# A change to a kernel

A Trainium2 kernel in Tile. Each change is traced through the code before it is run; then its result is given, and at the end why.

## The inputs

From the reference program:

~~~python
D_MODEL = 1024
BATCH = 1
SEQ = 512
DEPTH = 2
POOL_WIDTH = 256
POOL_GROUPS = 4
POOL_GROUP_DIM = POOL_WIDTH // POOL_GROUPS
POOL_WINDOWS = (2, 4, 8, 16)
ATTN_HEADS = 4
ATTN_QK_DIM = 64
ATTN_V_DIM = 2 * ATTN_QK_DIM
ATTN_QK_WIDTH = ATTN_HEADS * 2 * ATTN_QK_DIM
ATTN_WIDTH = ATTN_HEADS * ATTN_V_DIM
Q_BLOCK = 128
LRU_WIDTH = 256
LRU_BLOCKS = 4
LRU_BLOCK_DIM = LRU_WIDTH // LRU_BLOCKS
LRU_CONV_WIDTH = 4
LRU_C = 8.0
LRU_DIRECTIONS = 2
N_BRANCH = 3
D_FF = 2816
NORM_EPS = 1e-6
SUBLN_EPS = 1e-5
IN_SPLITS = (POOL_WIDTH, ATTN_QK_WIDTH, ATTN_QK_WIDTH, ATTN_WIDTH, LRU_WIDTH, LRU_WIDTH, N_BRANCH * D_MODEL)
IN_WIDTH = 256 + 512 + 512 + 512 + 256 + 256 + 3 * 1024
kernel_name = "hybrid_pool_diffattn_rglru_encoder"
_first_inputs = setup_inputs
_narrow_inputs = setup_inputs
~~~

The reference program's inputs, by name, type and shape:

~~~text
x: float32 [1, 512, 1024]
ffn1_norm: float32 [2, 1024]
ffn1_w_in: float32 [2, 1024, 5632]
ffn1_w_out: float32 [2, 2816, 1024]
mix_norm: float32 [2, 1024]
w_in: float32 [2, 1024, 5376]
pool_w: float32 [2, 4, 64, 64]
pool_scale: float32 [2, 256]
attn_lambda: float32 [2, 4, 64]
attn_subln: float32 [2, 128]
lru_conv_w: float32 [2, 4, 256]
lru_conv_b: float32 [2, 256]
lru_w_a: float32 [2, 2, 4, 64, 64]
lru_b_a: float32 [2, 2, 256]
lru_w_x: float32 [2, 2, 4, 64, 64]
lru_b_x: float32 [2, 2, 256]
lru_lambda: float32 [2, 2, 256]
w_branch_pool: float32 [2, 256, 1024]
w_branch_attn: float32 [2, 512, 1024]
w_branch_lru: float32 [2, 256, 1024]
merge_bias: float32 [2, 3, 1024]
w_out: float32 [2, 1024, 1024]
ffn2_norm: float32 [2, 1024]
ffn2_w_in: float32 [2, 1024, 5632]
ffn2_w_out: float32 [2, 2816, 1024]
final_norm: float32 [1024]
~~~

## The kernel

This version passes the check below.

~~~python
import math
from contextlib import ExitStack
import concourse.bass as bass
import concourse.tile as tile
from concourse import mybir
from concourse._compat import with_exitstack
F32 = mybir.dt.float32
F32R = mybir.dt.float32r
AF = mybir.ActivationFunctionType
ALU = mybir.AluOpType
ADD, SUB, MUL, MAX, MIN = ALU.add, ALU.subtract, ALU.mult, ALU.max, ALU.min
PSUM = bass.MemoryType.PSUM
DEPTH = 2
D = 1024
S = 512
KD = D // 128
DFF = 2816
KF = DFF // 128
NH = 4
EPS = 1e-6
SUB_EPS = 1e-5
WINDOWS = (2, 4, 8, 16)
LAM_INIT = [0.8 - 0.6 * math.exp(-0.3 * l) for l in range(DEPTH)]
SLOPES = [2.0 ** (-2.0 * (h + 1)) for h in range(NH)]
OFF_P, OFF_Q, OFF_K, OFF_V, OFF_LX, OFF_LG, OFF_G = 0, 256, 768, 1280, 1792, 2048, 2304
PCOLS = {}
NP = 0
for _name, _n in [
    ("g1", 8), ("gm", 8), ("g2", 8), ("mb", 24), ("ba", 4), ("bx", 4), ("lam", 4), ("ps", 2),
    ("sub", 1), ("cw", 8), ("cb", 2), ("lp", 4),
]:
    PCOLS[_name] = (NP, _n)
    NP += _n
NPAR = DEPTH * NP + 8
C_ID, C_ONE, C_DIST, C_EDGE, C_INVW, C_EPS = 0, 128, 256, 256 + 896, 256 + 896 + 32, 256 + 896 + 34
NCST = C_EPS + 2
SLOTS = 72
LOOK = 2
AHEAD = 2.0
class Block:
    def __init__(self, load):
        self.load = load
        self.raw = None
class Counted:
    def __init__(self, eng, fixed, rate):
        self.eng, self.fixed, self.rate, self.t = eng, fixed, rate, 0.0
    def __getattr__(self, name):
        fn = getattr(self.eng, name)
        def call(*args, **kw):
            o = kw["out"] if "out" in kw else args[0]
            n = 1
            for d in o.shape[1:]:
                n *= d
            rate = self.rate
            if name in ("tensor_copy", "tensor_scalar"):
                rate *= 0.5
            if name == "matmul" and kw["rhs"].dtype == F32:
                rate *= 4.0
            self.t += self.fixed + n * rate
            return fn(*args, **kw)
        return call
class Unit:
    def __init__(self, block, view, mm, after, nk=8, cost=5.2, shape=None):
        self.block = block
        self.view = view
        self.mm = mm
        self.after = after
        self.nk = nk
        self.cost = cost
        self.shape = shape or [8, 128]
        self.hi = self.lo = None
        self.late = 0
@with_exitstack
def trunk_kernel(ctx, tc, xT, pm, cst, bd, f1i, f1o, win, wbp, wba, wbl, wout, f2i, f2o, out):
    nc = tc.nc
    V, A, PE, SP = Counted(nc.vector, 0.075, 0.00104), Counted(nc.scalar, 0.14, 0.00083), Counted(nc.tensor, 0.0, 0.00042), nc.sync
    cp_ = ctx.enter_context(tc.tile_pool(name="const", bufs=1))
    sp = ctx.enter_context(tc.tile_pool(name="slots", bufs=SLOTS))
    rp = ctx.enter_context(tc.tile_pool(name="raw", bufs=3))
    wp = ctx.enter_context(tc.tile_pool(name="whl", bufs=3))
    dp = ctx.enter_context(tc.tile_pool(name="pad", bufs=2))
    mp = ctx.enter_context(tc.tile_pool(name="small", bufs=24))
    pp = ctx.enter_context(tc.tile_pool(name="psum", bufs=8, space=PSUM))
    def slot(dt=F32, name="s"):
        return sp.tile([128, S], dt, tag="s", name=name)
    def bank(name="ps"):
        return pp.tile([128, S], F32, tag="ps", name=name)
    def small(n=1):
        return mp.tile([128, 4], F32, tag="m", name="m")[:, 0:n]
    def f(t):
        return t.bitcast(F32)
    def hilo(src, name):
        hi, lo = slot(F32R, name + "h"), slot(F32R, name + "l")
        A.activation(out=hi, in_=src, func=AF.Copy)
        V.tensor_tensor(out=lo, in0=src, in1=f(hi), op=SUB)
        return hi, lo
    def mm3(acc, wh, wl, zh, zl, first, last):
        PE.matmul(acc, lhsT=wh, rhs=zh, start=first, stop=False)
        PE.matmul(acc, lhsT=wh, rhs=zl, start=False, stop=False)
        PE.matmul(acc, lhsT=wl, rhs=zh, start=False, stop=last)
    par = cp_.tile([128, NPAR], F32, tag="par", name="par")
    cs = cp_.tile([128, NCST], F32, tag="cst", name="cst")
    hmb = cp_.tile([128, DEPTH * 24], F32, tag="hmb", name="hmb")
    hab = cp_.tile([128, DEPTH * 8], F32, tag="hab", name="hab")
    sp4 = cp_.tile([128, DEPTH * 4], F32, tag="sp4", name="sp4")
    nlam = cp_.tile([128, DEPTH], F32, tag="nlam", name="nlam")
    subg = cp_.tile([128, DEPTH], F32, tag="subg", name="subg")
    ident = cs[:, C_ID:C_ID + 128]
    ones = cs[:, C_ONE:C_ONE + 128]
    def pc(l, name, i):
        o = l * NP + PCOLS[name][0] + i
        return par[:, o:o + 1]
    def pcs(l, name):
        o = l * NP + PCOLS[name][0]
        return par[:, o:o + PCOLS[name][1]]
    x = [None] * KD
    st = {}
    def z_chunk(m, gain):
        zh, zl = slot(F32R, "zh"), slot(F32R, "zl")
        A.activation(out=zh, in_=x[m], func=AF.Copy, scale=gain(m))
        V.scalar_tensor_tensor(out=zl, in0=x[m], scalar=gain(m), in1=f(zh), op0=MUL, op1=SUB)
        st["z"][m] = (zh, zl)
        sq_chunk(m)
    def sq_chunk(m):
        if m == 0:
            st["acc"] = slot(name="acc")
            A.activation(out=st["acc"], in_=x[m], func=AF.Square)
        else:
            q = slot(name="sq")
            A.activation(out=q, in_=x[m], func=AF.Square)
            V.tensor_tensor(out=st["acc"], in0=st["acc"], in1=q, op=ADD)
    def rsqrt_newton(y0, m):
        t, r = slot(name="nt"), slot(name="r")
        V.tensor_tensor(out=t, in0=y0, in1=y0, op=MUL)
        V.scalar_tensor_tensor(out=t, in0=t, scalar=-0.5, in1=m, op0=MUL, op1=MUL)
        V.scalar_tensor_tensor(out=r, in0=t, scalar=1.5, in1=y0, op0=ADD, op1=MUL)
        return r
    def inv_rms(acc, n, eps, col):
        ps = bank("nrm")
        PE.matmul(ps, lhsT=ones, rhs=acc, start=True, stop=True)
        y0, m = slot(name="y0"), slot(name="m")
        A.activation(out=y0, in_=ps, func=AF.Abs_reciprocal_sqrt, scale=1.0 / n, bias=cs[:, C_EPS + col:C_EPS + col + 1])
        V.tensor_scalar(out=m, in0=ps, scalar1=1.0 / n, scalar2=eps, op0=MUL, op1=ADD)
        return rsqrt_newton(y0, m)
    def norm_R():
        st["R"] = inv_rms(st.pop("acc"), D, EPS, 0)
    units = []
    hooks = {}
    def add_hook(i, fn):
        hooks.setdefault(i, []).append(fn)
    def blk(pieces):
        def load(raw):
            for dst, src in pieces:
                SP.dma_start(out=dst(raw), in_=src)
        return Block(load)
    def cols_block(w, c0, n=256):
        return blk([(
            lambda raw: raw[:, 0:8 * n].rearrange("p (k f) -> p k f", f=n),
            w[:, c0:c0 + n].rearrange("(k p) f -> p k f", p=128),
        )])
    def col_view(s, n=256, k=8, c=128):
        return lambda raw: raw[:, 0:k * n].rearrange("p (k f) -> p k f", f=n)[:, :, s * c:(s + 1) * c]
    def zmm(get_bank, nk=KD, src="z"):
        def mm(u, k0, k1):
            if k0 == 0:
                get_bank(True)
            acc = get_bank(False)
            for k in range(k0, k1):
                zh, zl = st[src][k]
                mm3(acc, u.hi[:, k * 128:(k + 1) * 128], u.lo[:, k * 128:(k + 1) * 128], zh, zl, k == 0, k == nk - 1)
        return mm
    def new_bank_fn(box):
        def g(make):
            if make:
                box["ps"] = bank()
            return box["ps"]
        return g
    def ffn(l, wi, wo, next_gain, last):
        h = [None] * KF
        def pair(j, bg, bu, s):
            box, bx2 = {}, {}
            def after_gate():
                g, th = slot(name="g"), slot(name="th")
                V.tensor_tensor(out=g, in0=box["ps"], in1=st["R"], op=MUL)
                A.activation(out=th, in_=g, func=AF.Tanh, scale=0.5)
                V.scalar_tensor_tensor(out=g, in0=th, scalar=1.0, in1=g, op0=ADD, op1=MUL)
                V.tensor_tensor(out=g, in0=g, in1=st["R"], op=MUL)
                box["g"] = g
            def after_up():
                g = box["g"]
                V.tensor_tensor(out=g, in0=bx2["ps"], in1=g, op=MUL)
                h[j] = hilo(g, "h")
            units.append(Unit(bg, col_view(s), zmm(new_bank_fn(box)), after_gate))
            units.append(Unit(bu, col_view(s), zmm(new_bank_fn(bx2)), after_up))
        for jj in range(KF // 2):
            bg, bu = cols_block(wi, jj * 256), cols_block(wi, DFF + jj * 256)
            pair(2 * jj, bg, bu, 0)
            pair(2 * jj + 1, bg, bu, 1)
        kbs = [(0, 8), (8, 15), (15, KF)]
        for cg in range(4):
            blocks = []
            for k0, k1 in kbs:
                blocks.append(blk([(
                    lambda raw, n=k1 - k0: raw[:, 0:n * 256].rearrange("p (k f) -> p k f", f=256),
                    wo[k0 * 128:k1 * 128, cg * 256:(cg + 1) * 256].rearrange("(k p) f -> p k f", p=128),
                )]))
            boxes = [{}, {}]
            order = [(b, s) for b in range(3) for s in range(2)] if cg < 3 else [(b, s) for s in range(2) for b in range(3)]
            for b, s in order:
                k0, k1 = kbs[b]
                def mm(u, a0, a1, k0=k0, k1=k1, box=boxes[s]):
                    if k0 == 0:
                        box["ps"] = bank()
                    for k in range(k0, k1):
                        o = (k - k0) * 128
                        mm3(box["ps"], u.hi[:, o:o + 128], u.lo[:, o:o + 128], h[k][0], h[k][1], k == 0, k == KF - 1)
                def after(m=2 * cg + s, box=boxes[s], fin=b == 2):
                    if not fin:
                        return
                    if m == 0:
                        st["z"] = [None] * KD
                    V.scalar_tensor_tensor(out=x[m], in0=box["ps"], scalar=0.25, in1=x[m], op0=MUL, op1=ADD)
                    if last:
                        sq_chunk(m)
                    else:
                        z_chunk(m, next_gain)
                n = k1 - k0
                units.append(Unit(blocks[b], col_view(s, 256, n), mm, after, nk=n, cost=0.65 * n, shape=[n, 128]))
    def mixer(l, side):
        g = {}
        proj = lambda off, n=256: cols_block(win[l], off, n)
        def tile128(block, s, after):
            box = {}
            units.append(Unit(block, col_view(s), zmm(new_bank_fn(box)), lambda: after(box["ps"])))
        lx, xf = [None] * 2, [None] * 2
        lru = {}
        def after_lx(c):
            def fn(ps):
                lx[c] = slot(name="lx")
                V.tensor_tensor(out=lx[c], in0=ps, in1=st["R"], op=MUL)
                if c == 1:
                    side.add("lru", lru_steps())
            return fn
        def conv(c):
            t = slot(name="xf")
            A.activation(out=t, in_=lx[c], func=AF.Identity, scale=pc(l, "cw", 2 * 2 + c), bias=pc(l, "cb", c))
            for j, (o0, o1, i0) in ((0, (2, S, 0)), (1, (1, S, 0)), (3, (0, S - 1, 1))):
                V.scalar_tensor_tensor(
                    out=t[:, o0:o1], in0=lx[c][:, i0:i0 + o1 - o0], scalar=pc(l, "cw", 2 * j + c), in1=t[:, o0:o1], op0=MUL, op1=ADD)
            xf[c] = t
            lx[c] = None
        def lru_gate(d, c):
            e = d * 2 + c
            r, i = bank("r"), bank("i")
            PE.matmul(r, lhsT=g["bd"][:, e * 128:(e + 1) * 128], rhs=xf[c], start=True, stop=True)
            PE.matmul(i, lhsT=g["bd"][:, (4 + e) * 128:(5 + e) * 128], rhs=xf[c], start=True, stop=True)
            th, a, t, ix = slot(name="thr"), slot(name="a"), slot(name="tl"), slot(name="ix")
            A.activation(out=th, in_=r, func=AF.Tanh, scale=0.5, bias=hab[:, l * 8 + e:l * 8 + e + 1])
            A.activation(out=ix, in_=i, func=AF.Tanh, scale=0.5, bias=hab[:, l * 8 + 4 + e:l * 8 + 5 + e])
            sc = sp4[:, l * 4 + e:l * 4 + e + 1]
            A.activation(out=a, in_=th, func=AF.Exp, scale=sc, bias=sc)
            A.activation(out=t, in_=th, func=AF.Tanh, scale=sc, bias=sc)
            A.activation(out=th, in_=a, func=AF.Square)
            V.scalar_tensor_tensor(out=ix, in0=ix, scalar=1.0, in1=xf[c], op0=ADD, op1=MUL)
            V.scalar_tensor_tensor(out=t, in0=th, scalar=1.0, in1=t, op0=ADD, op1=MUL)
            V.tensor_scalar(out=t, in0=t, scalar1=-1.0, scalar2=1e-26, op0=MUL, op1=MAX)
            lru[d, c] = (a, t, ix)
        def lru_root():
            for key in [k for k in lru if k[0] != "h"]:
                a, m, ix = lru[key]
                y0 = slot(name="y0")
                A.activation(out=y0, in_=m, func=AF.Abs_reciprocal_sqrt)
                lru[key] = (a, m, ix, y0)
        def lru_scan(d, c):
            a, m, ix, y0 = lru.pop((d, c))
            V.tensor_tensor(out=m, in0=m, in1=y0, op=MUL)
            V.tensor_tensor(out=y0, in0=m, in1=y0, op=MUL)
            V.tensor_scalar(out=y0, in0=y0, scalar1=-0.25, scalar2=0.75, op0=MUL, op1=ADD)
            V.tensor_tensor(out=m, in0=m, in1=y0, op=MUL)
            V.tensor_tensor(out=m, in0=m, in1=ix, op=MUL)
            hh = slot(name="hs")
            if d == 0:
                V.tensor_tensor_scan(out=hh, data0=a, data1=m, initial=0.0, op0=MUL, op1=ADD)
            else:
                V.tensor_tensor_scan(out=hh[:, ::-1], data0=a[:, ::-1], data1=m[:, ::-1], initial=0.0, op0=MUL, op1=ADD)
            lru["h", d, c] = hh
        def lru_out(c):
            hs = lru.pop(("h", 0, c))
            V.tensor_tensor(out=hs, in0=hs, in1=lru.pop(("h", 1, c)), op=ADD)
            V.scalar_tensor_tensor(out=hs, in0=hs, scalar=0.5, in1=g.pop(("gelu", c)), op0=MUL, op1=MUL)
            g["lru", c] = hilo(hs, "lr")
        def lru_steps():
            yield 2.2, lambda: conv(0)
            yield 2.2, lambda: conv(1)
            for c in range(2):
                for d in range(2):
                    yield 1.8, lambda d=d, c=c: lru_gate(d, c)
                yield 0.1, lru_root
                for d in range(2):
                    yield 3.6, lambda d=d, c=c: lru_scan(d, c)
            while ("gelu", 1) not in g:
                yield None, None
            for c in range(2):
                yield 2.0, lambda c=c: lru_out(c)
        def after_lg(c):
            def fn(ps):
                t, q = slot(name="lg"), slot(name="lq")
                V.tensor_tensor(out=t, in0=ps, in1=st["R"], op=MUL)
                A.activation(out=q, in_=t, func=AF.Square)
                k = math.sqrt(2.0 / math.pi)
                V.tensor_scalar(out=q, in0=q, scalar1=0.044715 * k, scalar2=k, op0=MUL, op1=ADD)
                V.tensor_tensor(out=q, in0=q, in1=t, op=MUL)
                A.activation(out=q, in_=q, func=AF.Tanh)
                V.scalar_tensor_tensor(out=t, in0=q, scalar=1.0, in1=t, op0=ADD, op1=MUL)
                g["gelu", c] = t
            return fn
        pads = {}
        def after_p(c):
            def fn(ps):
                P = dp.tile([128, 544], F32, tag="pad", name="pad")
                V.memset(P[:, 0:16], 0.0)
                V.memset(P[:, 528:544], 0.0)
                V.tensor_tensor(out=P[:, 16:528], in0=ps, in1=st["R"], op=MUL)
                pads[c] = P
                if c == 0:
                    side.add("pool", pool_steps())
            return fn
        def pool_win(c):
            P = pads.pop(c)
            W, o = dp.tile([128, 544], F32, tag="pad", name="padw"), slot(name="pw")
            tt = lambda out_, i0, i1: V.tensor_tensor(out=out_, in0=i0, in1=i1, op=ADD)
            if c == 0:
                tt(o[0:64], P[0:64, 15:527], P[0:64, 16:528])
                tt(W[64:128, 0:543], P[64:128, 0:543], P[64:128, 1:544])
                tt(o[64:128], W[64:128, 14:526], W[64:128, 16:528])
            else:
                tt(W[:, 0:543], P[:, 0:543], P[:, 1:544])
                tt(W[:, 0:541], W[:, 0:541], W[:, 2:543])
                tt(o[0:64], W[0:64, 12:524], W[0:64, 16:528])
                tt(W[64:128, 0:537], W[64:128, 0:537], W[64:128, 4:541])
                tt(o[64:128], W[64:128, 8:520], W[64:128, 16:528])
            e0 = C_EDGE + c * 16
            for t0, k in ((0, 0), (S - 8, 8)):
                V.tensor_tensor(out=o[:, t0:t0 + 8], in0=o[:, t0:t0 + 8], in1=cs[:, e0 + k:e0 + k + 8], op=MUL)
            V.scalar_tensor_tensor(out=o, in0=o, scalar=cs[:, C_INVW + c:C_INVW + c + 1], in1=P[:, 16:528], op0=MUL, op1=SUB)
            g["pw", c] = o
        def pool_mm(c):
            ps = bank("pool")
            PE.matmul(ps, lhsT=g["bd"][:, (8 + c) * 128:(9 + c) * 128], rhs=g.pop(("pw", c)), start=True, stop=True)
            hi, lo = slot(F32R, "ph"), slot(F32R, "pl")
            A.activation(out=hi, in_=ps, func=AF.Copy, scale=pc(l, "ps", c))
            V.scalar_tensor_tensor(out=lo, in0=ps, scalar=pc(l, "ps", c), in1=f(hi), op0=MUL, op1=SUB)
            g["pool", c] = (hi, lo)
        def pool_steps():
            for c in range(2):
                while c not in pads:
                    yield None, None
                yield 3.5, lambda c=c: pool_win(c)
            for c in range(2):
                yield 0.7, lambda c=c: pool_mm(c)
        vt, qk = [None] * 4, {}
        def v_rows(box):
            ps = bank("rt")
            for t in range(4):
                PE.transpose(ps[:, t * 128:(t + 1) * 128], st["R"][:, t * 128:(t + 1) * 128], ident)
            rc = small(4)
            V.tensor_copy(out=rc, in_=ps.rearrange("p (t c) -> p t c", c=128)[:, :, 0:1].rearrange("p t c -> p (t c)"))
            box["rc"] = rc
        def v_units():
            box = {}
            for q in range(2):
                b = blk([(
                    lambda raw: raw.rearrange("p (k f) -> p k f", f=512),
                    win[l][q * 512:(q + 1) * 512, OFF_V:OFF_V + 512].rearrange("(k p) f -> p k f", p=128),
                )])
                for s in range(2):
                    def mm(u, a0, a1, kk=q * 4 + s * 2):
                        if kk == 0:
                            box["ps"] = [bank("v") for _ in range(4)]
                        for t in range(4):
                            for k in (kk, kk + 1):
                                zh, zl = st["z"][k]
                                o = (k - kk) * 512
                                wh, wl = u.hi[:, o:o + 512], u.lo[:, o:o + 512]
                                th, tl = zh[:, t * 128:(t + 1) * 128], zl[:, t * 128:(t + 1) * 128]
                                acc = box["ps"][t]
                                PE.matmul(acc, lhsT=th, rhs=wh, start=k == 0, stop=False)
                                PE.matmul(acc, lhsT=th, rhs=wl, start=False, stop=False)
                                PE.matmul(acc, lhsT=tl, rhs=wh, start=False, stop=k == KD - 1)
                    def after(q=q, s=s):
                        if (q, s) == (0, 0):
                            v_rows(box)
                        if (q, s) != (1, 1):
                            return
                        for t in range(4):
                            hi, lo = slot(F32R, "vh"), slot(F32R, "vl")
                            rc = box["rc"][:, t:t + 1]
                            A.activation(out=hi, in_=box["ps"][t], func=AF.Copy, scale=rc)
                            V.scalar_tensor_tensor(out=lo, in0=box["ps"][t], scalar=rc, in1=f(hi), op0=MUL, op1=SUB)
                            vt[t] = (hi, lo)
                    units.append(Unit(
                        b, lambda raw, s=s: raw.rearrange("p (k f) -> p k f", f=512)[:, 2 * s:2 * s + 2, :],
                        mm, after, shape=[2, 512]))
        def after_q(h):
            def fn(ps):
                t = slot(name="q")
                V.scalar_tensor_tensor(out=t, in0=ps, scalar=-0.125 / SLOPES[h], in1=st["R"], op0=MUL, op1=MUL)
                qa = [slot(F32R, "qa0"), slot(F32R, "qa1")]
                for m in range(2):
                    a, b = slice(64 * m, 64 * m + 64), slice(64 - 64 * m, 128 - 64 * m)
                    A.activation(out=qa[m][a], in_=t[a], func=AF.Copy)
                    V.tensor_tensor(out=qa[m][b], in0=t[a], in1=f(qa[m])[a], op=SUB)
                qk["q", h] = qa
            return fn
        def after_k(h):
            def fn(ps):
                t = slot(name="k")
                V.tensor_tensor(out=t, in0=ps, in1=st["R"], op=MUL)
                kh = [slot(F32R, "kh0"), slot(F32R, "kh1")]
                kl = slot(F32R, "kl")
                for m in range(2):
                    a, b = slice(64 * m, 64 * m + 64), slice(64 - 64 * m, 128 - 64 * m)
                    A.activation(out=kh[m][a], in_=t[a], func=AF.Copy)
                    V.tensor_tensor(out=kl[a], in0=t[a], in1=f(kh[m])[a], op=SUB)
                    A.activation(out=kh[m][b], in_=t[a], func=AF.Copy)
                qk["k", h] = (kh, kl)
                if h == 0:
                    side.add("sc", score_steps())
                    side.add("av", av_steps())
            return fn
        wts = {}
        progress = {"t": -1}
        def score(h, qb):
            qa, (kh, kl) = qk["q", h], qk["k", h]
            ss = small(4)
            e = []
            for m in range(2):
                r = slice(64 * m, 64 * m + 64)
                ps = bank("sc")
                qs = slice(qb * 128, qb * 128 + 128)
                PE.matmul(ps, lhsT=qa[m][:, qs], rhs=kh[m], start=True, stop=False)
                PE.matmul(ps, lhsT=qa[m][r, qs], rhs=kl[r], start=False, stop=True)
                t = slot(name="e")
                c0 = C_DIST + 384 - 128 * qb
                V.tensor_tensor_reduce(
                    out=t, in0=ps, in1=cs[:, c0:c0 + S], op0=ADD, op1=MIN, scale=SLOPES[h], scalar=3.0e38, accum_out=ss[:, m:m + 1])
                A.activation(out=t, in_=t, func=AF.Exp, scale=-1.0, bias=ss[:, m:m + 1], accum_out=ss[:, 2 + m:3 + m])
                e.append(t)
            rs = small(2)
            V.reciprocal(rs, ss[:, 2:4])
            V.tensor_tensor(out=rs[:, 1:2], in0=rs[:, 1:2], in1=nlam[:, l:l + 1], op=MUL)
            A.activation(out=e[0], in_=e[0], func=AF.Copy, scale=rs[:, 0:1])
            V.scalar_tensor_tensor(out=e[0], in0=e[1], scalar=rs[:, 1:2], in1=e[0], op0=MUL, op1=ADD)
            wts[h, qb] = e[0]
            if qb == 3:
                del qk["q", h], qk["k", h]
        def score_steps():
            for h in range(NH):
                for qb in range(4):
                    while ("q", h) not in qk or ("k", h) not in qk or (h > 0 and qb >= 2 and progress["t"] < h - 1):
                        yield None, None
                    yield 2.3, lambda h=h, qb=qb: score(h, qb)
        wT, av = {}, {}
        def transp(h, kb):
            ps = bank("wT")
            for qb in range(4):
                PE.transpose(ps[:, qb * 128:(qb + 1) * 128], wts[h, qb][:, kb * 128:(kb + 1) * 128], ident)
            hi, lo = slot(F32R, "wh"), slot(F32R, "wl")
            A.activation(out=hi, in_=ps, func=AF.Copy)
            V.tensor_tensor(out=lo, in0=ps, in1=f(hi), op=SUB)
            wT[h, kb] = (hi, lo)
            if kb == 3:
                for qb in range(4):
                    del wts[h, qb]
                progress["t"] = h
        def avmm(h, kb):
            if kb == 0:
                av[h] = bank("av")
            vh, vl = vt[kb]
            wh, wl = wT.pop((h, kb))
            es = slice(h * 128, h * 128 + 128)
            mm3(av[h], vh[:, es], vl[:, es], wh, wl, kb == 0, kb == 3)
        def subln_sq(h):
            o, q = slot(name="o"), slot(name="oq")
            V.tensor_copy(out=o, in_=av.pop(h))
            A.activation(out=q, in_=o, func=AF.Square)
            g["o", h] = (o, q)
        def subln(h):
            o, q = g.pop(("o", h))
            r = inv_rms(q, 128, SUB_EPS, 1)
            V.scalar_tensor_tensor(out=o, in0=o, scalar=subg[:, l:l + 1], in1=r, op0=MUL, op1=MUL)
            g["attn", h] = hilo(o, "at")
        def av_steps():
            for h in range(NH):
                while (h, 3) not in wts:
                    yield None, None
                yield 1.2, lambda h=h: (transp(h, 0), transp(h, 1))
                yield 1.2, lambda h=h: (transp(h, 2), transp(h, 3), avmm(h, 0), avmm(h, 1))
                yield 0.6, lambda h=h: (avmm(h, 2), avmm(h, 3), subln_sq(h))
                yield 3.6, lambda h=h: subln(h)
        def after_gate(b, c):
            def fn(ps):
                t = slot(name="gt")
                V.tensor_tensor(out=t, in0=ps, in1=st["R"], op=MUL)
                o = l * 24 + b * 8 + c
                A.activation(out=t, in_=t, func=AF.Tanh, scale=0.5, bias=hmb[:, o:o + 1])
                g["gate", b, c] = t
            return fn
        def gates(b, cpair):
            block = proj(OFF_G + b * D + cpair * 256)
            for s in range(2):
                tile128(block, s, after_gate(b, cpair * 2 + s))
        def y02(cpair):
            cs0 = slice(cpair * 256, cpair * 256 + 256)
            b = blk([
                (lambda raw: raw[:, 0:512].rearrange("p (k f) -> p k f", f=256), wbp[l][:, cs0].rearrange("(k p) f -> p k f", p=128)),
                (lambda raw: raw[:, 512:1024].rearrange("p (k f) -> p k f", f=256), wbl[l][:, cs0].rearrange("(k p) f -> p k f", p=128)),
            ])
            box = {}
            def mm(u, a0, a1):
                while not all((n, c) in g for n in ("pool", "lru") for c in range(2)):
                    assert side.run(True)
                for s in range(2):
                    for bi, n in enumerate(("pool", "lru")):
                        ps = box[s, bi] = bank("y")
                        for k in range(2):
                            o = (bi * 2 + k) * 256 + s * 128
                            mm3(ps, u.hi[:, o:o + 128], u.lo[:, o:o + 128], *g[n, k], k == 0, k == 1)
                if cpair == 3:
                    for n in ("pool", "lru"):
                        for c in range(2):
                            del g[n, c]
            def after():
                for s in range(2):
                    c = cpair * 2 + s
                    t0, t2 = g.pop(("gate", 0, c)), g.pop(("gate", 2, c))
                    V.scalar_tensor_tensor(out=t0, in0=t0, scalar=1.0, in1=box[s, 0], op0=ADD, op1=MUL)
                    V.scalar_tensor_tensor(out=t2, in0=t2, scalar=1.0, in1=box[s, 1], op0=ADD, op1=MUL)
                    V.tensor_tensor(out=t0, in0=t0, in1=t2, op=ADD)
                    g["part", c] = t0
            units.append(Unit(b, lambda raw: raw[:, 0:1024].rearrange("p (k f) -> p k f", f=256), mm, after, shape=[4, 256]))
        def y1(cpair):
            b = blk([(
                lambda raw: raw[:, 0:1024].rearrange("p (k f) -> p k f", f=256),
                wba[l][:, cpair * 256:cpair * 256 + 256].rearrange("(k p) f -> p k f", p=128),
            )])
            box = {}
            def mm(u, a0, a1):
                while not all(("attn", h) in g for h in range(NH)):
                    assert side.run(True)
                for s in range(2):
                    ps = box[s] = bank("y1")
                    for k in range(4):
                        o = k * 256 + s * 128
                        mm3(ps, u.hi[:, o:o + 128], u.lo[:, o:o + 128], *g["attn", k], k == 0, k == 3)
                if cpair == 3:
                    for k in range(4):
                        del g["attn", k]
            def after():
                if cpair == 0:
                    st["mg"] = [None] * KD
                for s in range(2):
                    c = cpair * 2 + s
                    t, p = g.pop(("gate", 1, c)), g.pop(("part", c))
                    V.scalar_tensor_tensor(out=t, in0=t, scalar=1.0, in1=box[s], op0=ADD, op1=MUL)
                    V.tensor_tensor(out=t, in0=t, in1=p, op=ADD)
                    st["mg"][c] = hilo(t, "mg")
            units.append(Unit(b, lambda raw: raw[:, 0:1024].rearrange("p (k f) -> p k f", f=256), mm, after, shape=[4, 256]))
        def load_bd():
            g["bd"] = cp_.tile([128, 1280], F32, tag="bd", name="bd")
            SP.dma_start(out=g["bd"], in_=bd[l])
        n0 = len(units)
        b = proj(OFF_LX)
        for c in range(2):
            tile128(b, c, after_lx(c))
        add_hook(n0, load_bd)
        v_units()
        def qkheads(h0):
            bq, bk = proj(OFF_Q + h0 * 128), proj(OFF_K + h0 * 128)
            for s in range(2):
                tile128(bq, s, after_q(h0 + s))
            for s in range(2):
                tile128(bk, s, after_k(h0 + s))
        qkheads(0)
        b = proj(OFF_P)
        for c in range(2):
            tile128(b, c, after_p(c))
        b = proj(OFF_LG)
        for c in range(2):
            tile128(b, c, after_lg(c))
        gates(0, 0)
        gates(2, 0)
        gates(1, 0)
        gates(0, 1)
        gates(2, 1)
        qkheads(2)
        y02(0)
        gates(1, 1)
        gates(0, 2)
        gates(2, 2)
        y02(1)
        gates(1, 2)
        gates(0, 3)
        gates(2, 3)
        y02(2)
        gates(1, 3)
        y02(3)
        for cpair in range(4):
            y1(cpair)
        for cg in range(4):
            b = cols_block(wout[l], cg * 256)
            for s in range(2):
                box = {}
                def after(m=2 * cg + s, box=box):
                    if m == 0:
                        st["z"] = [None] * KD
                    V.scalar_tensor_tensor(out=x[m], in0=box["ps"], scalar=0.5, in1=x[m], op0=MUL, op1=ADD)
                    z_chunk(m, lambda mm_: pc(l, "g2", mm_))
                units.append(Unit(b, col_view(s), zmm(new_bank_fn(box), src="mg"), after))
    class Side:
        def __init__(self):
            self.threads = []
        def add(self, name, gen):
            self.threads.append([name, gen, None])
        def run(self, force=False):
            did = False
            low = PE.t - 6.0
            V.t, A.t = max(V.t, low), max(A.t, low)
            for t in list(self.threads):
                if t[2] is None:
                    t[2] = next(t[1], "end")
                    if t[2] == "end":
                        self.threads.remove(t)
                        continue
                    if t[2][1] is None:
                        t[2] = None
                        continue
                cost, fn = t[2]
                if not force and max(V.t, A.t) + cost > PE.t + AHEAD:
                    continue
                fn()
                did = True
                t[2] = None
            return did
    side = Side()
    def prologue():
        SP.dma_start(out=par, in_=pm)
        for m in range(KD):
            x[m] = slot(name="x")
        for m in range(2):
            SP.dma_start(out=x[m], in_=xT[m * 128:(m + 1) * 128, :])
    def prologue2():
        for m in range(2, KD):
            SP.dma_start(out=x[m], in_=xT[m * 128:(m + 1) * 128, :])
        SP.dma_start(out=cs, in_=cst)
    def prologue3():
        st["z"] = [None] * KD
        for m in range(KD):
            z_chunk(m, lambda mm_: pc(0, "g1", mm_))
    def derived():
        for l in range(DEPTH):
            V.tensor_scalar(out=hmb[:, l * 24:l * 24 + 24], in0=pcs(l, "mb"), scalar1=0.5, scalar2=None, op0=MUL)
            V.tensor_scalar(out=hab[:, l * 8:l * 8 + 4], in0=pcs(l, "ba"), scalar1=0.5, scalar2=None, op0=MUL)
            V.tensor_scalar(out=hab[:, l * 8 + 4:l * 8 + 8], in0=pcs(l, "bx"), scalar1=0.5, scalar2=None, op0=MUL)
            V.tensor_scalar(out=subg[:, l:l + 1], in0=pcs(l, "sub"), scalar1=1.0 - LAM_INIT[l], scalar2=None, op0=MUL)
            lam = pcs(l, "lam")
            w, q, s, p = small(4), small(4), small(4), small(4)
            A.activation(out=w, in_=lam, func=AF.Abs)
            A.activation(out=w, in_=w, func=AF.Exp, scale=-1.0)
            V.tensor_scalar(out=q, in0=w, scalar1=2.0, scalar2=None, op0=ADD)
            V.reciprocal(q, q)
            V.tensor_tensor(out=s, in0=w, in1=q, op=MUL)
            V.tensor_tensor(out=q, in0=s, in1=s, op=MUL)
            V.memset(p, 1.0 / 19.0)
            for n in (17, 15, 13, 11, 9, 7, 5, 3, 1):
                V.tensor_tensor(out=p, in0=p, in1=q, op=MUL)
                V.tensor_scalar(out=p, in0=p, scalar1=1.0 / n, scalar2=None, op0=ADD)
            V.tensor_tensor(out=p, in0=p, in1=s, op=MUL)
            V.tensor_scalar(out=w, in0=lam, scalar1=-1.0, scalar2=0.0, op0=MUL, op1=MAX)
            V.scalar_tensor_tensor(out=w, in0=p, scalar=2.0, in1=w, op0=MUL, op1=ADD)
            V.tensor_scalar(out=sp4[:, l * 4:l * 4 + 4], in0=w, scalar1=-4.0, scalar2=None, op0=MUL)
            lp = pcs(l, "lp")
            pr = small(2)
            V.tensor_tensor(out=pr[:, 0:1], in0=lp[:, 0:1], in1=lp[:, 1:2], op=MUL)
            V.tensor_tensor(out=pr[:, 1:2], in0=lp[:, 2:3], in1=lp[:, 3:4], op=MUL)
            ps = bank("lam")
            PE.matmul(ps[:, 0:2], lhsT=ones, rhs=pr, start=True, stop=True)
            e = small(2)
            A.activation(out=e, in_=ps[:, 0:2], func=AF.Exp)
            V.tensor_tensor(out=nlam[:, l:l + 1], in0=e[:, 1:2], in1=e[:, 0:1], op=SUB)
            V.tensor_scalar(out=nlam[:, l:l + 1], in0=nlam[:, l:l + 1], scalar1=-LAM_INIT[l], scalar2=None, op0=ADD)
    starts = {}
    def phase(fn, late):
        n = len(units)
        fn()
        for u in units[n:n + 2]:
            u.late = late
        starts[n] = late
    for l in range(DEPTH):
        phase(lambda: ffn(l, f1i[l], f1o[l], lambda m, l=l: pc(l, "gm", m), False), 1)
        n = len(units)
        mixer(l, side)
        for u in units[n:n + 2]:
            u.late = 1
        starts[n] = 1
        nw = len(units) - 8
        for u in units[nw:nw + 2]:
            u.late = 2
        last = l == DEPTH - 1
        phase(lambda: ffn(l, f2i[l], f2o[l], None if last else (lambda m, l=l: pc(l + 1, "g1", m)), last), 1)
    blocks = []
    for u in units:
        if not blocks or all(b is not u.block for b in blocks[-4:]):
            blocks.append(u.block)
    last_use = {}
    for i, u in enumerate(units):
        last_use[id(u.block)] = i
    state = {"dma": 0, "split": 0, "held": 0}
    def loads():
        while state["dma"] < len(blocks) and state["held"] < 3:
            b = blocks[state["dma"]]
            b.raw = rp.tile([128, 2048], F32, tag="raw", name="raw")
            b.load(b.raw)
            state["dma"] += 1
            state["held"] += 1
    def split(i):
        u = units[i]
        a, c = u.shape
        n = a * c
        u.hi = wp.tile([128, 1024], F32R, tag="wh", name="wh")
        u.lo = wp.tile([128, 1024], F32R, tag="wl", name="wl")
        src = u.view(u.block.raw)
        hi = u.hi[:, 0:n].rearrange("p (k f) -> p k f", f=c)
        lo = u.lo[:, 0:n].rearrange("p (k f) -> p k f", f=c)
        A.activation(out=hi, in_=src, func=AF.Copy)
        V.tensor_tensor(out=lo, in0=src, in1=f(hi), op=SUB)
        if last_use[id(u.block)] == i:
            u.block.raw = None
            state["held"] -= 1
            loads()
    def splits_to(i):
        while state["split"] < len(units) and state["split"] <= i:
            split(state["split"])
            state["split"] += 1
    def finish(i):
        u = units[i]
        u.after()
        u.hi = u.lo = None
        for fn in hooks.get(i, []):
            fn()
    with tc.manual_schedule():
        prologue()
        loads()
        prologue2()
        prologue3()
        i = 0
        while i < len(units):
            u = units[i]
            if u.late:
                w = units[i + 1]
                splits_to(i + 2)
                u.mm(u, 0, u.nk - u.late)
                if i in starts:
                    norm_R()
                w.mm(w, 0, w.nk - w.late)
                u.mm(u, u.nk - u.late, u.nk)
                w.mm(w, w.nk - w.late, w.nk)
                splits_to(i + 3)
                finish(i)
                finish(i + 1)
                i += 2
                if i == 2:
                    derived()
            else:
                splits_to(i + LOOK)
                u.mm(u, 0, u.nk)
                finish(i)
                side.run()
                i += 1
        r = inv_rms(st.pop("acc"), D, EPS, 0)
        for m in range(KD):
            o = DEPTH * NP + m
            V.scalar_tensor_tensor(out=x[m], in0=x[m], scalar=par[:, o:o + 1], in1=r, op0=MUL, op1=MUL)
            SP.dma_start(out=out[m * 128:(m + 1) * 128, :], in_=x[m])
_OUTS = [((1024, 512), "float32")]
def _constants():
    import numpy as np
    c = np.zeros((128, NCST), np.float32)
    c[:, C_ID:C_ID + 128] = np.eye(128, dtype=np.float32)
    c[:, C_ONE:C_ONE + 128] = 1.0
    c[:, C_DIST:C_DIST + 896] = np.abs(np.arange(128)[:, None] - (np.arange(896)[None, :] - 384))
    t = np.arange(S)
    for gr, w in enumerate(WINDOWS):
        count = np.minimum(t + w - w // 2, S) - np.maximum(t - w // 2, 0)
        ratio = w / count
        rows = slice((gr % 2) * 64, (gr % 2) * 64 + 64)
        e = C_EDGE + (gr // 2) * 16
        c[rows, e:e + 8] = ratio[:8]
        c[rows, e + 8:e + 16] = ratio[S - 8:]
        c[rows, C_INVW + gr // 2] = 1.0 / w
    c[:, C_EPS] = EPS
    c[:, C_EPS + 1] = SUB_EPS
    return c
def _columns(a):
    import numpy as np
    return np.ascontiguousarray(np.asarray(a).reshape(-1, 128).T)
def kernel(**inputs):
    import numpy as np
    import concourse.bacc as _bacc
    import concourse.tile as _tile
    from concourse import mybir as _mybir
    from concourse.bass_utils import run_bass_kernel_spmd as _run
    i = {k: np.asarray(v) for k, v in inputs.items()}
    xT = np.ascontiguousarray(i["x"][0].T)
    pm = np.zeros((128, NPAR), np.float32)
    bd = np.zeros((DEPTH, 128, 10, 128), np.float32)
    for l in range(DEPTH):
        cols = {
            "g1": _columns(i["ffn1_norm"][l]), "gm": _columns(i["mix_norm"][l]), "g2": _columns(i["ffn2_norm"][l]),
            "mb": _columns(i["merge_bias"][l]), "ba": _columns(i["lru_b_a"][l]), "bx": _columns(i["lru_b_x"][l]),
            "lam": _columns(i["lru_lambda"][l]), "ps": _columns(i["pool_scale"][l]), "sub": _columns(i["attn_subln"][l]),
            "cw": _columns(i["lru_conv_w"][l]), "cb": _columns(i["lru_conv_b"][l]),
        }
        for name, a in cols.items():
            o = l * NP + PCOLS[name][0]
            pm[:, o:o + a.shape[1]] = a
        o = l * NP + PCOLS["lp"][0]
        pm[0:64, o:o + 4] = i["attn_lambda"][l].T
        for s in range(2):
            r = slice(64 * s, 64 * s + 64)
            for c in range(2):
                for d in range(2):
                    bd[l, r, d * 2 + c, r] = i["lru_w_a"][l, d, 2 * c + s]
                    bd[l, r, 4 + d * 2 + c, r] = i["lru_w_x"][l, d, 2 * c + s]
                bd[l, r, 8 + c, r] = i["pool_w"][l, 2 * c + s]
    pm[:, DEPTH * NP:] = _columns(i["final_norm"])
    given = {
        "xT": xT, "pm": pm, "cst": _constants(), "bd": bd.reshape(DEPTH, 128, 1280),
        "f1i": i["ffn1_w_in"], "f1o": i["ffn1_w_out"], "win": i["w_in"], "wbp": i["w_branch_pool"],
        "wba": i["w_branch_attn"], "wbl": i["w_branch_lru"], "wout": i["w_out"],
        "f2i": i["ffn2_w_in"], "f2o": i["ffn2_w_out"],
    }
    nc = _bacc.Bacc("TRN2", target_bir_lowering=False, num_devices=1)
    arrays, args = {}, []
    for name, a in given.items():
        a = np.ascontiguousarray(a)
        arrays[f"in_{name}_dram"] = a
        args.append(nc.dram_tensor(f"in_{name}_dram", a.shape, _mybir.dt.from_np(a.dtype), kind="ExternalInput").ap())
    for n, (shape, dtype) in enumerate(_OUTS):
        dt = _mybir.dt.from_np(np.dtype(dtype))
        args.append(nc.dram_tensor(f"out_{n}_dram", shape, dt, kind="ExternalOutput").ap())
    with _tile.TileContext(nc) as tc:
        trunk_kernel(tc, *args)
    r = _run(nc, [arrays], core_ids=[0])
    got = r.results[0]["out_0_dram"]
    return np.ascontiguousarray(got.T).reshape(1, 512, 1024)
~~~

## The check

Each version is built for the chip and then run in the instruction-level simulator with its race detector on. The run must end, and the outputs must be finite and agree with the reference within bounds. A version can fail by a data race, a semaphore race, a deadlock, NaN or inf, wrong values, a read of memory that it has not written, or a refusal by the build. The simulator fills memory that was never written with NaN and refuses most reads of bytes that still belong to an earlier tile. Tile gives a tile its slot at its first write; tiles of one tag take their slots in the order in which the code first writes them, while other ready work may be reordered; a deadlock over slots is found when the kernel is built.

## Change 1, to the kernel above

~~~diff
--- before.py
+++ after.py
@@ -26,17 +26,19 @@
 PCOLS = {}
 NP = 0
 for _name, _n in [
-    ("g1", 8), ("gm", 8), ("g2", 8), ("mb", 24), ("ba", 4), ("bx", 4), ("lam", 4), ("ps", 2),
+    ("g1", 8), ("gm", 8), ("g2", 8), ("mb", 24), ("bab", 8), ("ps", 2),
     ("sub", 1), ("cw", 8), ("cb", 2), ("lp", 4),
 ]:
     PCOLS[_name] = (NP, _n)
     NP += _n
-NPAR = DEPTH * NP + 8
+LAM0 = DEPTH * NP
+FIN0 = LAM0 + DEPTH * 4
+NPAR = FIN0 + 8
 C_ID, C_ONE, C_DIST, C_EDGE, C_INVW, C_EPS = 0, 128, 256, 256 + 896, 256 + 896 + 32, 256 + 896 + 34
 NCST = C_EPS + 2
 SLOTS = 72
 LOOK = 2
-AHEAD = 2.0
+AHEAD = 4.0
 class Block:
     def __init__(self, load):
         self.load = load
@@ -86,7 +88,7 @@
     def bank(name="ps"):
         return pp.tile([128, S], F32, tag="ps", name=name)
     def small(n=1):
-        return mp.tile([128, 4], F32, tag="m", name="m")[:, 0:n]
+        return mp.tile([128, 8], F32, tag="m", name="m")[:, 0:n]
     def f(t):
         return t.bitcast(F32)
     def hilo(src, name):
@@ -139,6 +141,7 @@
         ps = bank("nrm")
         PE.matmul(ps, lhsT=ones, rhs=acc, start=True, stop=True)
         y0, m = slot(name="y0"), slot(name="m")
+        A.t += 2.6
         A.activation(out=y0, in_=ps, func=AF.Abs_reciprocal_sqrt, scale=1.0 / n, bias=cs[:, C_EPS + col:C_EPS + col + 1])
         V.tensor_scalar(out=m, in0=ps, scalar1=1.0 / n, scalar2=eps, op0=MUL, op1=ADD)
         return rsqrt_newton(y0, m)
@@ -266,6 +269,7 @@
             V.tensor_scalar(out=t, in0=t, scalar1=-1.0, scalar2=1e-26, op0=MUL, op1=MAX)
             lru[d, c] = (a, t, ix)
         def lru_root():
+            A.t += 2.6
             for key in [k for k in lru if k[0] != "h"]:
                 a, m, ix = lru[key]
                 y0 = slot(name="y0")
@@ -322,7 +326,8 @@
                 V.memset(P[:, 528:544], 0.0)
                 V.tensor_tensor(out=P[:, 16:528], in0=ps, in1=st["R"], op=MUL)
                 pads[c] = P
-                if c == 0:
+                pool_win(c)
+                if c == 1:
                     side.add("pool", pool_steps())
             return fn
         def pool_win(c):
@@ -352,10 +357,6 @@
             V.scalar_tensor_tensor(out=lo, in0=ps, scalar=pc(l, "ps", c), in1=f(hi), op0=MUL, op1=SUB)
             g["pool", c] = (hi, lo)
         def pool_steps():
-            for c in range(2):
-                while c not in pads:
-                    yield None, None
-                yield 3.5, lambda c=c: pool_win(c)
             for c in range(2):
                 yield 0.7, lambda c=c: pool_mm(c)
         vt, qk = [None] * 4, {}
@@ -620,13 +621,15 @@
     class Side:
         def __init__(self):
             self.threads = []
-        def add(self, name, gen):
-            self.threads.append([name, gen, None])
+            self.gap = 0
+        def add(self, name, gen, wait=1):
+            self.threads.append([name, gen, None, self.gap + wait])
         def run(self, force=False):
             did = False
-            low = PE.t - 6.0
-            V.t, A.t = max(V.t, low), max(A.t, low)
+            self.gap += 1
             for t in list(self.threads):
+                if t[3] >= self.gap and not force:
+                    continue
                 if t[2] is None:
                     t[2] = next(t[1], "end")
                     if t[2] == "end":
@@ -657,38 +660,52 @@
         st["z"] = [None] * KD
         for m in range(KD):
             z_chunk(m, lambda mm_: pc(0, "g1", mm_))
-    def derived():
-        for l in range(DEPTH):
-            V.tensor_scalar(out=hmb[:, l * 24:l * 24 + 24], in0=pcs(l, "mb"), scalar1=0.5, scalar2=None, op0=MUL)
-            V.tensor_scalar(out=hab[:, l * 8:l * 8 + 4], in0=pcs(l, "ba"), scalar1=0.5, scalar2=None, op0=MUL)
-            V.tensor_scalar(out=hab[:, l * 8 + 4:l * 8 + 8], in0=pcs(l, "bx"), scalar1=0.5, scalar2=None, op0=MUL)
-            V.tensor_scalar(out=subg[:, l:l + 1], in0=pcs(l, "sub"), scalar1=1.0 - LAM_INIT[l], scalar2=None, op0=MUL)
-            lam = pcs(l, "lam")
-            w, q, s, p = small(4), small(4), small(4), small(4)
+    def derived_steps():
+        def halves():
+            for l in range(DEPTH):
+                V.tensor_scalar(out=hmb[:, l * 24:l * 24 + 24], in0=pcs(l, "mb"), scalar1=0.5, scalar2=None, op0=MUL)
+                V.tensor_scalar(out=hab[:, l * 8:l * 8 + 8], in0=pcs(l, "bab"), scalar1=0.5, scalar2=None, op0=MUL)
+                V.tensor_scalar(out=subg[:, l:l + 1], in0=pcs(l, "sub"), scalar1=1.0 - LAM_INIT[l], scalar2=None, op0=MUL)
+        n = DEPTH * 4
+        lam = par[:, LAM0:LAM0 + n]
+        w, q, s, p = small(n), small(n), small(n), small(n)
+        def start():
             A.activation(out=w, in_=lam, func=AF.Abs)
             A.activation(out=w, in_=w, func=AF.Exp, scale=-1.0)
             V.tensor_scalar(out=q, in0=w, scalar1=2.0, scalar2=None, op0=ADD)
             V.reciprocal(q, q)
             V.tensor_tensor(out=s, in0=w, in1=q, op=MUL)
             V.tensor_tensor(out=q, in0=s, in1=s, op=MUL)
-            V.memset(p, 1.0 / 19.0)
-            for n in (17, 15, 13, 11, 9, 7, 5, 3, 1):
-                V.tensor_tensor(out=p, in0=p, in1=q, op=MUL)
-                V.tensor_scalar(out=p, in0=p, scalar1=1.0 / n, scalar2=None, op0=ADD)
-            V.tensor_tensor(out=p, in0=p, in1=s, op=MUL)
+            V.memset(p, 0.0)
+        def series(ns):
+            for k in ns:
+                V.scalar_tensor_tensor(out=p, in0=p, scalar=1.0 / k, in1=q, op0=ADD, op1=MUL)
+        def end():
+            V.scalar_tensor_tensor(out=p, in0=p, scalar=1.0, in1=s, op0=ADD, op1=MUL)
             V.tensor_scalar(out=w, in0=lam, scalar1=-1.0, scalar2=0.0, op0=MUL, op1=MAX)
             V.scalar_tensor_tensor(out=w, in0=p, scalar=2.0, in1=w, op0=MUL, op1=ADD)
-            V.tensor_scalar(out=sp4[:, l * 4:l * 4 + 4], in0=w, scalar1=-4.0, scalar2=None, op0=MUL)
-            lp = pcs(l, "lp")
-            pr = small(2)
-            V.tensor_tensor(out=pr[:, 0:1], in0=lp[:, 0:1], in1=lp[:, 1:2], op=MUL)
-            V.tensor_tensor(out=pr[:, 1:2], in0=lp[:, 2:3], in1=lp[:, 3:4], op=MUL)
+            V.tensor_scalar(out=sp4, in0=w, scalar1=-4.0, scalar2=None, op0=MUL)
+        pr = small(2 * DEPTH)
+        def lam_dot():
+            for l in range(DEPTH):
+                lp = pcs(l, "lp")
+                V.tensor_tensor(out=pr[:, 2 * l:2 * l + 1], in0=lp[:, 0:1], in1=lp[:, 1:2], op=MUL)
+                V.tensor_tensor(out=pr[:, 2 * l + 1:2 * l + 2], in0=lp[:, 2:3], in1=lp[:, 3:4], op=MUL)
+        def lam_sum():
             ps = bank("lam")
-            PE.matmul(ps[:, 0:2], lhsT=ones, rhs=pr, start=True, stop=True)
-            e = small(2)
-            A.activation(out=e, in_=ps[:, 0:2], func=AF.Exp)
-            V.tensor_tensor(out=nlam[:, l:l + 1], in0=e[:, 1:2], in1=e[:, 0:1], op=SUB)
-            V.tensor_scalar(out=nlam[:, l:l + 1], in0=nlam[:, l:l + 1], scalar1=-LAM_INIT[l], scalar2=None, op0=ADD)
+            PE.matmul(ps[:, 0:2 * DEPTH], lhsT=ones, rhs=pr, start=True, stop=True)
+            e = small(2 * DEPTH)
+            A.activation(out=e, in_=ps[:, 0:2 * DEPTH], func=AF.Exp)
+            for l in range(DEPTH):
+                V.tensor_tensor(out=nlam[:, l:l + 1], in0=e[:, 2 * l + 1:2 * l + 2], in1=e[:, 2 * l:2 * l + 1], op=SUB)
+                V.tensor_scalar(out=nlam[:, l:l + 1], in0=nlam[:, l:l + 1], scalar1=-LAM_INIT[l], scalar2=None, op0=ADD)
+        yield 0.5, halves
+        yield 0.8, start
+        yield 0.8, lambda: series((19, 17, 15, 13, 11))
+        yield 0.8, lambda: series((9, 7, 5, 3))
+        yield 0.8, end
+        yield 0.4, lam_dot
+        yield 0.4, lam_sum
     starts = {}
     def phase(fn, late):
         n = len(units)
@@ -744,6 +761,7 @@
             state["split"] += 1
     def finish(i):
         u = units[i]
+        V.t, A.t = max(V.t, PE.t), max(A.t, PE.t)
         u.after()
         u.hi = u.lo = None
         for fn in hooks.get(i, []):
@@ -770,7 +788,7 @@
                 finish(i + 1)
                 i += 2
                 if i == 2:
-                    derived()
+                    side.add("derived", derived_steps())
             else:
                 splits_to(i + LOOK)
                 u.mm(u, 0, u.nk)
@@ -779,7 +797,7 @@
                 i += 1
         r = inv_rms(st.pop("acc"), D, EPS, 0)
         for m in range(KD):
-            o = DEPTH * NP + m
+            o = FIN0 + m
             V.scalar_tensor_tensor(out=x[m], in0=x[m], scalar=par[:, o:o + 1], in1=r, op0=MUL, op1=MUL)
             SP.dma_start(out=out[m * 128:(m + 1) * 128, :], in_=x[m])
 _OUTS = [((1024, 512), "float32")]
@@ -817,13 +835,14 @@
     for l in range(DEPTH):
         cols = {
             "g1": _columns(i["ffn1_norm"][l]), "gm": _columns(i["mix_norm"][l]), "g2": _columns(i["ffn2_norm"][l]),
-            "mb": _columns(i["merge_bias"][l]), "ba": _columns(i["lru_b_a"][l]), "bx": _columns(i["lru_b_x"][l]),
-            "lam": _columns(i["lru_lambda"][l]), "ps": _columns(i["pool_scale"][l]), "sub": _columns(i["attn_subln"][l]),
+            "mb": _columns(i["merge_bias"][l]), "bab": np.concatenate([_columns(i["lru_b_a"][l]), _columns(i["lru_b_x"][l])], axis=1),
+            "ps": _columns(i["pool_scale"][l]), "sub": _columns(i["attn_subln"][l]),
             "cw": _columns(i["lru_conv_w"][l]), "cb": _columns(i["lru_conv_b"][l]),
         }
         for name, a in cols.items():
             o = l * NP + PCOLS[name][0]
             pm[:, o:o + a.shape[1]] = a
+        pm[:, LAM0 + 4 * l:LAM0 + 4 * l + 4] = _columns(i["lru_lambda"][l])
         o = l * NP + PCOLS["lp"][0]
         pm[0:64, o:o + 4] = i["attn_lambda"][l].T
         for s in range(2):
@@ -833,7 +852,7 @@
                     bd[l, r, d * 2 + c, r] = i["lru_w_a"][l, d, 2 * c + s]
                     bd[l, r, 4 + d * 2 + c, r] = i["lru_w_x"][l, d, 2 * c + s]
                 bd[l, r, 8 + c, r] = i["pool_w"][l, 2 * c + s]
-    pm[:, DEPTH * NP:] = _columns(i["final_norm"])
+    pm[:, FIN0:] = _columns(i["final_norm"])
     given = {
         "xT": xT, "pm": pm, "cst": _constants(), "bd": bd.reshape(DEPTH, 128, 1280),
         "f1i": i["ffn1_w_in"], "f1o": i["ffn1_w_out"], "win": i["w_in"], "wbp": i["w_branch_pool"],
~~~

### Trace

1. Diff, hunk by hunk.
- PCOLS: "ba", "bx" and "lam" become "bab" 8. LAM0 and FIN0 are new; NPAR stays 162. AHEAD goes from 2.0 to 4.0.
- `small` tiles grow to [128, 8], tag "m", 24 bufs.
- `A.t += 2.6` in `inv_rms` and `lru_root` (model clock only).
- `after_p` calls `pool_win(c)` itself; the pool thread is added at c == 1 (tags "pad", "s").
- Side: `gap`/`wait`. The floor `PE.t - 6.0` is gone.
- `derived` becomes a seven-step thread (tag "m", one "ps" bank).
- `finish`: `V.t, A.t = max(V.t, PE.t), max(A.t, PE.t)`.
- Final norm and host packing use FIN0, LAM0 and "bab".

2. Parameters. Old NP is 8+8+8+24+4+4+4+2+1+8+2+4 = 77; new NP is 73. LAM0 = 146, FIN0 = 154, NPAR = 162. The host writes `pm[:, LAM0 + 4 * l:...]` and `pm[:, FIN0:]`, 8 columns. "bab" holds b_a in 0..3 and b_x in 4..7, which match `hab` at `l * 8 + e` and `l * 8 + 4 + e`. The layout agrees.

3. Series. p starts at 0, and each step gives (p + 1/k)·q for k = 19..3, then (p + 1)·s. The old Horner form expands to the same sum. Values are unchanged.

4. Are `hmb`, `hab`, `sp4` and `nlam` written before the mixer reads them? The thread is added after the first pair of ffn1. An ffn unit costs PE 24 × 512 × 0.00042 = 5.16; V spends about 1.14 on the split and 1.2 to 1.8 on `after`. Once the lead that V has from the prologue is used up, V.t is therefore about PE.t + 1.8 at most, and costs up to 0.8 pass under 4. Seven steps finish within roughly ten of the 68 units. Seven small tiles are far below 24. Closed.

5. Pads, two bufs: P0, W0, then P1, W1. `pool_win(0)` finishes with P0 and W0 before P1 is written. No overlap beyond two.

6. The side gate. A step runs unforced only if `max(V.t, A.t) + cost <= PE.t + AHEAD`. `finish` lifts V.t to at least PE.t just before `u.after()`. A single V.tensor_tensor over 512 columns adds 0.075 + 0.532 = 0.607. What happens to steps of cost 3.6, namely `lru_scan` and `subln`? 0.607 + 3.6 = 4.207 > 4.0. Every mixer unit from v11 onward has at least one such V op in `after`. lru is the first live thread, so no PE work inside the run precedes its test. For av, a preceding score adds about 2.0 to V and 0.43 to PE, which is worse. With no score, V.t is still at least PE.t + 0.607. Both wait for `side.run(True)`, first reached in the mm of y02(0). Under the old floor V.t could sit 6 below PE.t, so these steps could run.

7. Does that stall pile up slots of tag "s" (72)? Follow mixer l = 0, one step per thread per run. The lx pair is in the late branch, which has no run. v00: lru skipped by wait. v01: conv(0). v10: conv(1). v11: `after` is 4 V ops, 2.43 + 1.8 > 4, blocked. q0: 1.82 + 1.8 = 3.62, lru_gate(0,0). q1: lru_gate(1,0). k0: lru_root. k1 and later: lru_scan(0,0) blocked.
Live after k1: x 8, z 16, R 1, vt 8 = 33. lru holds a, m, ix and y0 for two directions = 8, plus xf[1] = 9, giving 42. Heads 0 and 1 hold 2 + 2 + 1 each = 10, giving 52.

8. k1: score needs 1.82 + 2.3 = 4.12, blocked. p0 and p1: `pool_win` puts V about 3.4 to 4.6 ahead, blocked. lg0 and lg1: V ops sum to 2.16, and 4.46 > 4 blocks score; pool_mm at 0.7 fits. Live after lg1: 52 + gelu 2 + pool 4 = 58.

9. Gate units: 0.607 + 2.3 = 2.9, so one score per unit.
- gates(0,0) and gates(2,0): 4 gates, scores (0,0..3). qk of head 0 is freed: 58 + 4 + 4 − 5 = 61; then transp(0,0..1) adds 4: 65.
- gates(1,0) first: gate 66, score(1,0) 67, transp(0,2) 69; the transposes of transp(0,3) then release the four wts before its own two tiles are written. That leaves 67, and two avmm leave 63. This fits.
- gates(1,0) second: gate 64, score(1,1) 65, last avmm frees 4, `subln_sq` adds o and q: 63. From here subln(0) is blocked.
- gates(0,1): two gates, scores (1,2) and (1,3), qk of head 1 freed: 63 + 2 + 2 − 5 = 62.
- gates(2,1): 64. sc waits for q of head 2; av sits at subln(0).

10. Independent recount at this point: 33 base, 9 lru, 4 pool, 2 gelu, 10 gates, 4 wts of head 1, 2 for o and q = 64. It agrees.
- q2, q3: `qa` 2 each: 68.
- k2: t 69, kh0 70, kl 71, kh1 72; t dies, leaving 71. Score(2,0) again needs 4.12, blocked; running it would only add a tile.
- k3: t takes 72, and `A.activation(out=kh[m][a], ...)` first-writes kh0 as the 73rd.

11. Could any of the 72 be released first? Each tile's last reader is later in code. z is read by later gates; vt by avmm of heads 1 to 3; a, m, ix, y0 and xf by the forced lru steps; gates by y02(0), y02(1) and y1(0); pool by the y02 units; gelu by lru_out; wts by transp(1, ·); o and q by subln(0); the head 2 tiles by score(2, ·). All of them follow k3's `after` in code order: those on the in-order V and A queues are behind first writes of the same tag, and those on PE likely wait for such work. If fewer scores had run, head 1 would keep its 5 tiles as well as the wts made so far, instead of 4 wts, so small errors in the clock estimates do not rescue the count.

12. PSUM for `lam_sum` is one bank for columns 0:4, one start/stop matmul into fp32, read by A only afterwards. Legal and ordered. `small` growth is at most 24 × 16 bytes per partition, trivial.

13. Weighing: arithmetic and layout hold. The new clock floor with AHEAD 4.0 keeps cost-3.6 steps from ever running unforced in the mixer, and the held tiles need 73 of 72 "s" slots at `after_k(3)`. The forecast is a slot deadlock, found when the kernel is built, before any value is computed.

Verdict before the run: it deadlocks (chance of passing: 8 in 100).

### Result

The version deadlocked.

~~~text
DeadlockException: Deadlock detected!
Tile raw_3797 (needed by I-3798, InstDMACopy from kernel.py::157) is waiting for a slot of tag 'raw' (without tag= or offset=, a tile's tag is its name) of pool 'raw' (bufs=3); all of that tag's slots are held by raw_3605, raw_3676, raw_3715.
Tile kl_3786 (needed by I-3788, InstTensorTensor from kernel.py::62) is waiting for a slot of tag 's' of pool 'slots' (bufs=72); all of that tag's slots are held by a_2781, a_2836, e_3365, e_3442, e_3502, e_3555, gt_3136, gt_3188, gt_3238, gt_3290, gt_3358, gt_3435, gt_3495, gt_3548, gt_3598, gt_3632, ix_2783, ix_2838, k_3782, kh0_3744, kh0_3784, kh1_3745, kl_3746, lg_3048, lg_3093, o_3462, ph_3058, ph_3103, pl_3059, pl_3104, qa0_3666, qa0_3705, qa1_3667, qa1_3706, r_2542, tl_2782, tl_2837, vh_2723, vh_2727, vh_2731, vh_2735, vl_2724, vl_2728, vl_2732, vl_2736, x_86, x_87, x_88, x_89, x_90, x_ [cut]
Tile i_3885 (needed by I-3887, InstMatmult from kernel.py::62) is waiting for a slot of tag 'ps' of pool 'psum' (bufs=8); all of that tag's slots are held by nrm_3825, r_3884, sc_3808, sc_3814, sc_3849, sc_3855, wT_3866, wT_3875.
If the tiles on a line above must be live at the same time, raise bufs= for their tag or give some of them another tag.
  line 871, in kernel: with _tile.TileContext(nc) as tc:
~~~

## Trying a fix

Steps 6 to 11 found this: kl_3786 finds no "s" slot among 72 in the k3 work, one tile later than step 11 forecast. Held a_2781, a_2836 and o_3462 are the blocked lru_scan and subln inputs. The gate needs room for a 3.6 step behind the unit's Vector work.

~~~diff
--- before.py
+++ after.py
@@ -39,5 +39,5 @@
 SLOTS = 72
 LOOK = 2
-AHEAD = 4.0
+AHEAD = 12.0
 class Block:
     def __init__(self, load):
~~~

With 12.0, a 3.6 step passes behind one unit's work, so both lru_scan pairs and subln(0), subln(1) should finish before head 2. The recount gives about 66 slots after k3. The new high point is transp(2, 2) in the gates(1,1) stretch, about 71 of 72, because score(3, 0) runs earlier. Scores may slip a unit or two around lg1, where the count is lower. SBUF is unchanged; the narrow margin is the main risk. Chance of passing: 83 in 100.

The patched version passed the check.

The run confirms that the `AHEAD` gate caused the deadlock; the peak of 71 and the order of scores stay estimates, and the patched version was not run on a chip. It cures the fault for the check, and gives up the limit of 4.0 on how far side work may run ahead. The added line in `finish` is the other place. "one tile later than step 11 forecast": step 10 named the 73rd tile.

## Why change 1 failed

A slot of tag "s" is taken at the first write and freed after the last reader, so a gate that puts off the last readers must still let enough of them be emitted before a write needs a 73rd tile, unless enough of those emitted later can run without waiting for a slot of that tag, themselves or through their inputs or the work ahead of them on their engine. That a slot is taken at the first write comes from the check's text, and the 72 from `SLOTS`. Before the change the floor `PE.t - 6.0` let `V.t` sit below `PE.t`, and likely let the steps of cost 3.6 run in earlier gaps. The raw and PSUM lines are likely consequences.

On a chip. The build stops while the instructions are being ordered, so no program exists and nothing reaches a chip.

The trace in hindsight. Steps 6 to 10 decided it: the blocked 3.6 steps and the slot count. Step 10 "`A.activation(out=kh[m][a], ...)` first-writes kh0 as the 73rd" is false: `kh0_3784` holds a slot and `kl_3786` waits. Step 11 "o and q by subln(0)" counts q as unreleasable. No oq tile stands between `o_3462` and `ph_3058`, and `nrm_3825` is held, so the matmul in `subln(0)`, which needs only a bank, likely ran early and freed q. Of the 71 held after `k2`, 70 then stay held. Three smaller numbers are also false, without effect on the verdict. Steps 8 and 10 give a score behind a k unit 4.12 from the Vector work alone, but the gate takes the larger clock, and the four activations of `after_k` add 2.26 to `A.t`, so the sum is at least 4.56 and the score stays blocked. Step 6 gives a score 0.43 of PE time, but its four matmuls of 512 columns add 0.86, which still leaves `V.t` further ahead than 0.607. Step 4 counts seven small tiles, but `w`, `q`, `s`, `p`, `pr` and `e` are six. The message settles the ten gates, four e tiles of head 1 and the stalled lru tiles. The patched version changes only the threshold and passes, which bears out step 6.

To carry over. When a change alters the cost clock or threshold that decides when deferred steps are emitted, compute whether the dearest step can still pass the gate, then count the live tiles of its tag up to the next forced drain, leaving out those whose last reader can run without waiting for a slot of that tag, itself or through its inputs or the work ahead of it on its engine.
